# A change to a kernel

A Trainium2 kernel in Tile. Each change is traced through the code before it is run; then its result is given, and at the end why.

## The inputs

From the reference program:

~~~python
D_MODEL = 1024
BATCH = 1
SEQ = 256
DEPTH = 2
N_HEADS_MLA = 8
MLA_QK_NOPE = 64
MLA_QK_ROPE = 32
MLA_V = 64
MLA_Q_RANK = 768
MLA_KV_RANK = 256
MLA_QK = MLA_QK_NOPE + MLA_QK_ROPE
N_HEADS_SB = 8
SB_HEAD = 64
N_HEADS_MOBA = 8
MOBA_HEAD = 64
MOBA_BLOCK = 256
MOBA_TOPK = 3
MOBA_Q_CHUNK = 32
Q_BLOCK = 128
ROPE_THETA = 500000.0
PARTIAL_ROPE_DIM = MOBA_HEAD // 4
D_FF = 4 * D_MODEL
N_BRANCH = 3
EPS = 1e-6
NEG_INF = -1e30
W_MLA = N_HEADS_MLA * MLA_V
W_SB = N_HEADS_SB * SB_HEAD
W_MOBA = N_HEADS_MOBA * MOBA_HEAD
IN_SPLITS = (MLA_Q_RANK, MLA_KV_RANK, MLA_QK_ROPE, 3 * W_SB, 3 * W_MOBA, N_BRANCH * D_MODEL)
D_IN = sum(IN_SPLITS)
SPLIT_POINTS = [int(v) for v in np.cumsum(IN_SPLITS)[:-1]]
HEAD_DIM = 64
FOX_HEADS = 4
NSA_HEADS = 8
NSA_KV_GROUPS = 2
DIL_HEADS = 4
MIX_WIDTH = (FOX_HEADS + NSA_HEADS + DIL_HEADS) * HEAD_DIM
DIL_PATTERNS = ((128, 1), (512, 4), (2048, 16))
ROPE_DIM = HEAD_DIM // 4
CMP_BLOCK = 32
CMP_STRIDE = 16
CMP_HIDDEN = 4 * HEAD_DIM
def setup_inputs(seed=0):
    out = dict(first_inputs(seed))
    for name, value in second_inputs(seed + 1).items():
        if name != "x":
            out[name + "_2"] = value
    return out
def setup_inputs(seed=0):
    import zlib
    import numpy as np
    out = dict(_drawn_inputs(seed))
    spreads = {}
    factors = {'norm1_g': 4.941,
     'norm2_g': 2.817,
     'q_norm_g': 8.0,
     'kv_norm_g': 8.0,
     'b_nsa_gate_2': 22.605,
     'cmp_pos_k_2': 8.0,
     'conv_b_2': 5.143}
    for name, (base, spread) in spreads.items():
        noise = np.random.default_rng([zlib.crc32(name.encode()), seed]).standard_normal(out[name].shape)
        drawn = base * np.exp(spread * noise) if base else spread * noise
        out[name] = __import__('jax').numpy.asarray(drawn.astype(out[name].dtype))
    for name, factor in factors.items():
        out[name] = (out[name] * factor).astype(out[name].dtype)
    return out
~~~

## The kernel

This version passes the check below. Parts that the changes do not touch are left out, as marked.

~~~python
import math
import numpy as np
import concourse.bass as bass
import concourse.tile as tile
from concourse import mybir
F32 = mybir.dt.float32
I32 = mybir.dt.int32
R = mybir.dt.float32r
AF = mybir.ActivationFunctionType
OP = mybir.AluOpType
AX = mybir.AxisListType.X
P = 128
S = 256
D = 1024
# ... lines 15 to 18 left out
def shape_consts():
# ... lines 20 to 46 left out
    first, second = np.concatenate([inv32, inv16] * 2), np.concatenate([inv16] * 2)
# ... lines 48 to 59 left out
class Net:
    def __init__(self, tc, ctx, T, out):
        self.tc, self.nc, self.T, self.out = tc, tc.nc, T, out
        pool = lambda **k: ctx.enter_context(tc.tile_pool(**k))
        self.cp = pool(name="cp", bufs=1)
# ... lines 65 to 83 stand in the diff
        return self.nc.scalar.activation(out, in_, func, **k)
    def tt(self, out, a, b, op):
        return self.nc.vector.tensor_tensor(out, a, b, op=op)
    def ts(self, out, a, s1, op0, s2=None, op1=None):
        if op1 is None:
            return self.nc.vector.tensor_scalar(out, a, s1, None, op0=op0)
        return self.nc.vector.tensor_scalar(out, a, s1, s2, op0=op0, op1=op1)
    def stt(self, out, a, s, b, op0, op1):
        return self.nc.vector.scalar_tensor_tensor(out, a, s, b, op0=op0, op1=op1)
    def mm(self, out, l, r, start, stop):
        self.nc.tensor.matmul(out, l, r, start=start, stop=stop)
    def split(self, H, L, src):
        self.act(H, src)
        self.tt(L, src, H.bitcast(F32), OP.subtract)
    def wload(self, parts, kc, n):
        raw = self.wp.tile([P, kc, n], F32, name=self.nm("wr"), tag="wr", bufs=3)
# ... lines 100 to 129 stand in the diff
        for k0 in range(0, K, step):
            kc = min(step, K - k0)
            w = self.weights(W, k0, kc, c0, n)
            for t in range(2):
                for k in range(kc):
# ... lines 135 to 147 stand in the diff
        cst = cp.tile([P, CONST_W], F32, name="cst", tag="cst")
# ... lines 149 to 151 left out
        self.eps = cp.tile([P, 1], F32, name="eps", tag="eps")
        nc.vector.memset(self.eps, EPS)
        self.one = cp.tile([P, 1], F32, name="one", tag="one")
# ... lines 155 to 160 left out
    def columns(self):
        T, nc = self.T, self.nc
        self.col = {}
        for tag, names in (("col0", ("norm1_g", "norm2_g", "b_ada")),
                           ("col1", ("q_norm_g", "kv_norm_g", "attn_pre_norm_2", "ffn_pre_norm_2"))):
            st = self.g2((P, P))
            at, spans = 0, []
            for n in names:
                m = T[n].shape[0] * T[n].shape[1] // P
# ... lines 170 to 176 stand in the diff
            for n, a, m in spans:
                self.col[n] = [col[:, a + l * m // 2:a + (l + 1) * m // 2] for l in range(2)]
    def rope_tables(self):
        nc, cp = self.nc, self.cp
# ... lines 181 to 183 left out
        for at, n, i0, pos in ((0, 48, 0, "positions"), (96, 16, 48, "positions_2")):
            pi = self.t("posi", [P, 2], I32, 2)
# ... lines 186 to 221 left out
        for name, at, step, s0, c0, half in (("rt0", 0, 48, 0, 24, 16), ("rt1", 0, 48, 16, 40, 8), ("rt2", 96, 16, 0, 8, 8)):
            CS = cp.tile([P, 2, half], F32, name=name + "c", tag=name + "c")
            SN = cp.tile([P, 2, 2, half], F32, name=name + "s", tag=name + "s")
# ... lines 225 to 229 left out
        self.rope_mla, self.rope_mb, self.rope_2 = tabs
    def rope(self, x1, x2, g, tab, t):
        CS, SN, half = tab
        cos = CS[:, t, None, :].to_broadcast([P, g, half])
        nsn = SN[:, t, None, 0, :].to_broadcast([P, g, half])
        sn = SN[:, t, None, 1, :].to_broadcast([P, g, half])
        a = self.t("ropea", [P, g, half], F32, 1)
        b = self.t("ropeb", [P, g, half], F32, 1)
        self.tt(a, x2, nsn, OP.mult)
        self.tt(b, x1, sn, OP.mult)
        self.tt(x1, x1, cos, OP.mult)
        self.tt(x2, x2, cos, OP.mult)
        self.tt(x1, x1, a, OP.add)
        self.tt(x2, x2, b, OP.add)
    def bcast(self, src, n, tag="mod", bufs=2):
        b = (self.b if tag == "bcs" else self.t)(tag, [P, n], F32, bufs)
        self.nc.gpsimd.dma_start(b, src[None, :].to_broadcast([P, n]))
        return b
    def rstd(self, parts, width, junk):
# ... lines 249 to 257 left out
        self.stt(ss[:, 5:6], r, ss[:, 4:5], r, OP.mult, OP.mult)
        self.ts(ss[:, 5:6], ss[:, 5:6], -0.5, OP.mult, 1.5, OP.add)
        self.tt(ss[:, 6:7], ss[:, 5:6], r, OP.mult)
        return ss[:, 6:7]
    def to_hT(self, H, L, src, t, gain, shift=None):
# ... lines 263 to 269 stand in the diff
            for i in range(a, b):
                o, p = h[:, i - a, :], ps[:, (i - a) * P:(i - a + 1) * P]
                g = gain[:, i:i + 1]
                if i % 2:
                    if shift is None:
# ... lines 275 to 281 left out
            sl = (slice(None), slice(a, b), slice(t * P, (t + 1) * P))
            self.split(H[sl], L[sl], h[:, 0:b - a, :])
    def norm_hT(self, gain, shift=None):
        H = self.t("hTh", [P, 8, S], R, 1)
        L = self.t("hTl", [P, 8, S], R, 1)
        for t in range(2):
            xn = self.t("xn", [P, D], F32, 2)
            r = self.rstd([self.x[t]], D, [xn])
            self.ts(xn, self.x[t], r, OP.mult)
# ... lines 291 to 297 stand in the diff
        st = self.t("st", [P, 8], F32, 4)
        sl = (slice(0, P), slice(P, 3 * P))
        for i in range(2):
            self.nc.vector.tensor_tensor_reduce(out=s[:, sl[i]], in0=ps[:, sl[i]], in1=mask[:, sl[i]], scale=1.0,
                                                scalar=3.0e38, op0=OP.add, op1=OP.min, accum_out=st[:, i:i + 1])
        for i in range(2):
            self.act(s[:, sl[i]], s[:, sl[i]], AF.Exp, scale=-1.0, bias=st[:, i:i + 1], accum_out=st[:, 2 + i:3 + i])
        if guard:
            self.ts(st[:, 2:4], st[:, 2:4], 1e-30, OP.max)
        self.nc.vector.reciprocal(st[:, 4:6], st[:, 2:4])
        if rscale is not None:
# ... lines 309 to 315 stand in the diff
        self.act(pT, pt[:, :3 * P])
        return pT
    def av(self, out, v, pT, first, last):
        self.mm(out, v(0), pT[:, 0:S], first, False)
# ... lines 320 to 326 stand in the diff
                pT = self.softmax_heads(qT, kT, mask, rs, guard)
                self.av(o, v, pT, i == 0, i == len(branches) - 1)
        self.split(H[:, chunk, :], L[:, chunk, :], ps[:, 0:S])
    def new_oT(self, n=4):
        return self.b("oTh", [P, n, S], R, 2), self.b("oTl", [P, n, S], R, 2)
    def transpose_rows(self, dst, src, t, scale=None):
# ... lines 333 to 339 stand in the diff
                self.act(dst[i][:, t * P:(t + 1) * P], ps[:, (i - a) * P:(i - a + 1) * P], scale=1.0 if scale is None else scale)
    def c_act(self):
        nc = self.nc
        c8 = self.g2((8, P))
        nc.scalar.dma_start(c8, self.T["c"].rearrange("o (k p) -> (o k) p", p=P))
        e = self.g2((8, P))
        self.act(e, c8, AF.Exp, scale=-1.0)
# ... lines 347 to 386 stand in the diff
            tmp = self.g2()
            self.tt(tmp, acc[h], gate[:, sl], OP.mult)
# ... lines 389 to 395 stand in the diff
        self.tt(zm, ps[:, :3 * P], c["zmask"], OP.add)
        e = self.g2((P, 3 * P))
        self.act(e, zm, AF.Abs)
# ... lines 399 to 405 stand in the diff
        self.tt(zm, zm, rp[:, :3 * P], OP.subtract)
# ... lines 407 to 427 stand in the diff
            else:
                self.tt(e, o, e, OP.mult)
# ... lines 430 to 481 stand in the diff
        for t in range(2):
            xn = self.t("xn", [P, D], F32, 2)
            r = self.rstd([lat[t][:, 0:768]], 768, [xn[:, 0:768]])
            r2 = self.rstd([lat[t][:, 768:1024]], 256, [xn[:, 768:1024]])
            self.ts(xn[:, 0:768], lat[t][:, 0:768], r, OP.mult)
            self.ts(xn[:, 768:1024], lat[t][:, 768:1024], r2, OP.mult)
# ... lines 488 to 495 stand in the diff
                row = self.g2()
# ... lines 497 to 503 stand in the diff
                         pt[0:96, :].rearrange("p (k c) -> p k c", c=P), scale=-1.0 / math.sqrt(96.0))
            self.rows_product(latT, 0, 6, T["w_uq"][l], 384 * part, 384, evac)
        for part in range(2):
            def evac(t, ps, part=part):
                row = self.g2()
                pv = ps.rearrange("p (g d) -> p g d", d=P)
                rv = row[:, 0:384].rearrange("p (g d) -> p g d", d=96)
# ... lines 511 to 562 stand in the diff
            junk = self.t("xn", [P, D], F32, 2)
            r = self.rstd([self.x[t]], D, [junk])
            self.stt(self.x[t], self.x[t], r, g, OP.mult, OP.mult)
    def post_norm(self, acc, g):
        for t in range(2):
            junk = self.t("xn", [P, D], F32, 2)
            r = self.rstd(acc[t], D, [junk[:, 0:512], junk[:, 512:1024]])
            for h in range(2):
                sl = slice(h * 512, (h + 1) * 512)
                tmp = self.g2()
                self.stt(tmp, acc[t][h], r, g[:, sl], OP.mult, OP.mult)
# ... lines 574 to 580 stand in the diff
        k2 = self.b("k2T", [P, 2, S], F32, 1)
        pv = ps.rearrange("p (g c) -> p g c", g=2)
        nc.vector.tensor_copy(k2[0:64], pv[0:64])
        nc.vector.tensor_copy(k2[64:128, :, 0:S - 1], pv[64:128, :, 1:S])
# ... lines 585 to 591 stand in the diff
        win = self.b("win", [P, 16, 32], F32, 1)
        nc.vector.memset(win, 0.0)
        for g in range(2):
            src = k2[:, g, 0:240].rearrange("p (n j) -> p j n", j=16)
            for j0, src in ((0, k2[:, g, 0:240]), (8, k2[:, g, 16:256])):
                sv = src.rearrange("p (n j a) -> p j n a", j=8, a=2)[:, :, :, 0]
                self.tt(win[:, j0:j0 + 8, g * 16:g * 16 + 15], sv,
                        posT[:, j0:j0 + 8, None].to_broadcast([P, 8, 15]), OP.add)
# ... lines 600 to 606 stand in the diff
                j = 8 * u + k
                self.mm(hp[0:32, 0:256], wh[:, j, :], w[k][0], j == 0, False)
                self.mm(hp[0:32, 0:256], wh[:, j, :], w[k][1], False, False)
                self.mm(hp[0:32, 0:256], wl[:, j, :], w[k][0], False, j == 15)
        nc.vector.tensor_copy(win_out, hp[0:32, 0:256])
    def nsa_compressed(self, l, rows_k, rows_v):
        nc, T = self.nc, self.T
# ... lines 614 to 616 left out
        u = self.b("gu", [64, 256], F32, 1)
# ... lines 618 to 629 stand in the diff
        nc.vector.tensor_copy(hT, ps[:, 0:P].rearrange("p (c n) -> p c n", c=2))
        hV = self.b("hidV", [P, 2, P], F32, 1)
        for c in range(2):
            nc.vector.tensor_copy(hV[:, c, :].rearrange("p (i m) -> p i m", i=4),
                                  hT[:, c, None, 32:64].to_broadcast([P, 4, 32]))
        w2 = self.b("w2", [P, 2, 2, 64], F32, 1)
        nc.gpsimd.dma_start(w2[:, 0], T["cmp_w2_k_2"][l].rearrange("(c p) d -> p c d", p=P))
# ... lines 637 to 649 stand in the diff
        self.tt(vb, vp[:, None, 0:64].to_broadcast([P, 8, 64]), self.c["hblk"][:, :, None].to_broadcast([P, 8, 64]), OP.mult)
        return kc, vb
# ... lines 652 to 660 stand in the diff
        gates = self.b("gates", [P, 2, 24], F32, 1)
        kcr, vcr = [None, None], [None, None]
        def evac_q(t, ps):
            row = self.g2()
            self.act(row.rearrange("p (i g d) -> p g i d", i=4, g=2), ps.rearrange("p (g i d) -> p g i d", g=2, i=4))
            rv = row.rearrange("p (g d) -> p g d", d=64)
            self.rope(rv[:, :, 0:8], rv[:, :, 8:16], 8, tab, t)
            self.transpose_rows([nq[:, i, :] for i in range(4)], row, t, -0.125)
        def evac_kv(t, ps):
            kr = self.b("kcr", [P, 2, 2, 64], F32, 2)
            vr = self.b("vcr", [P, 2, 2, 64], F32, 2)
            row = self.g2()
            self.act(row[:, 0:512], ps)
            rv = row.rearrange("p (g d) -> p g d", d=64)
# ... lines 675 to 683 left out
        def evac_w(t, ps):
            row = self.g2()
            self.act(row[:, 0:280], ps)
            rv = row[:, 0:128].rearrange("p (g d) -> p g d", d=64)
# ... lines 688 to 691 left out
            self.tt(gt, row[:, 256:280], bg, OP.add)
            self.act(gt, gt, AF.Exp, scale=-1.0)
            self.ts(gt, gt, 1.0, OP.add)
            nc.vector.reciprocal(gt, gt)
# ... lines 696 to 704 stand in the diff
        sc = self.b("sc", [P, 2, 8, 16], F32, 1)
# ... lines 706 to 716 left out
        self.act(sc, sc, AF.Exp, scale=-1.0)
# ... lines 718 to 723 left out
        for t in range(2):
            self.tt(rd[:, t].rearrange("p (i g) -> p i g", g=2), rd[:, t].rearrange("p (i g) -> p i g", g=2),
# ... lines 726 to 738 stand in the diff
                h = 4 * j + i
                self.mm(o, vb[:, 2 * i + j, :], pcT, True, False)
                for b in range(2):
                    gs = gates.rearrange("p t (h b) -> p t h b", b=3)[:, :, h, 1 + b]
# ... lines 743 to 753 stand in the diff
            self.act(v_n[:, t, 256:512], ps[:, 0:256])
            self.tt(lf[:, t, :], ps[:, 256:260], bf, OP.add)
        self.rows_product(hT, 0, 8, W, 512, 260, evac_f)
# ... lines 757 to 759 left out
        self.act(la, la, AF.Exp, scale=-1.0)
# ... lines 761 to 773 stand in the diff
                h, r = 2 * i + j, slice(64 * j, 64 * j + 64)
# ... lines 775 to 780 stand in the diff
            rv = row.rearrange("p (g d) -> p g d", d=64)
            self.rope(rv[:, :, 0:8], rv[:, :, 8:16], 8, tab, t)
            self.transpose_rows([fqk[:, 4 + i, :] for i in range(2)], row[:, 0:256], t, -0.125)
# ... lines 784 to 794 stand in the diff
            a = order[n]
            if 2 <= a < 6:
                parts = [(slice(64 * j, 64 * j + 64),
                          Wo[256 + 256 * j + 64 * (a - 2):256 + 256 * j + 64 * a, :].rearrange("(k p) c -> p k c", p=64))
                         for j in range(2)]
# ... lines 800 to 810 stand in the diff
            if half == 0:
                nc.gpsimd.dma_start(cr, T["conv_w_2"][l, 0:2].rearrange("j (c p) -> (j c) p", p=P))
# ... lines 813 to 824 stand in the diff
                u = ps[:, m * S:(m + 1) * S]
                ch = chunk + m
                self.act(d, u, AF.Identity, scale=cw[:, 2, ch:ch + 1], bias=cw[:, 3, ch:ch + 1])
                self.stt(d[:, 1:S], u[:, 0:S - 1], cw[:, 1, ch:ch + 1], d[:, 1:S], OP.mult, OP.add)
                self.stt(d[:, 2:S], u[:, 0:S - 2], cw[:, 0, ch:ch + 1], d[:, 2:S], OP.mult, OP.add)
# ... lines 830 to 852 stand in the diff
            self.nc.sync.dma_start(self.out[0, t * P:(t + 1) * P, :], self.x[t])
def network(tc, T, out, layers1=(0, 1), final=True, layers2=(0, 1)):
    from contextlib import ExitStack
    with ExitStack() as ctx:
        n = Net(tc, ctx, T, out)
        n.setup()
        if layers1:
# ... lines 860 to 869 stand in the diff
        with tc.tile_pool(name="b2", bufs=1) as n.bp:
# ... lines 871 to 883 left out
    arrays, T = {}, {}
# ... lines 885 to 887 left out
        T[name] = nc.dram_tensor(f"in_{name}_dram", a.shape, mybir.dt.from_np(a.dtype), kind="ExternalInput").ap()
# ... lines 889 to 896 left out
~~~

## The check

Each version is built for the chip and then run in the instruction-level simulator with its race detector on. The run must end, and the outputs must be finite and agree with the reference within bounds. A version can fail by a data race, a semaphore race, a deadlock, NaN or inf, wrong values, a read of memory that it has not written, or a refusal by the build. The simulator fills memory that was never written with NaN and refuses most reads of bytes that still belong to an earlier tile. Tile gives a tile its slot at its first write; tiles of one tag take their slots in the order in which the code first writes them, while other ready work may be reordered; a deadlock over slots is found when the kernel is built. The race detector takes semaphore waits and drains, with what follows from them, as order. Queue order serves between TensorE's matmuls and transposes, except in the row-tile case below; on another engine it does not order a compute instruction's write after an earlier compute instruction's read, whatever the distance. It also counts as data races, when nothing orders them, two engines on one PSUM bank and 32-partition quadrant, reads included; two matmuls from different row tiles of one tiling mode into one bank and quadrant; and two Pool instructions in which different Q7 cores both read or both write the same 16 partitions, the cores being counted from each operand's start partition. A wait on an engine's compute instruction covers its earlier compute instructions. Most reads of SBUF or PSUM bytes last written under another tensor's name are refused, padding included.

## Change 1, to the kernel above

~~~diff
--- before.py
+++ after.py
@@ -65,19 +65,22 @@
         self.wp = pool(name="wp", bufs=3)
         self.sp = pool(name="sp", bufs=2)
         self.bp = None
+        self.phase = "init"
+        self.nw = 4
+        self.mods, self.todo = {}, []
         self.pp = pool(name="pp", bufs=4, space=bass.MemoryType.PSUM)
         self.n = 0
     def nm(self, s):
         self.n += 1
-        return f"{s}_{self.n}"
+        return f"{s}.{self.phase}_{self.n}"
     def t(self, tag, shape, dt=F32, bufs=2):
         return self.sp.tile(list(shape), dt, name=self.nm(tag), tag=tag, bufs=bufs)
     def b(self, tag, shape, dt=F32, bufs=1):
         return self.bp.tile(list(shape), dt, name=self.nm(tag), tag=tag, bufs=bufs)
     def g2(self, shape=(P, 512), dt=F32):
         return self.sp.tile(list(shape), dt, name=self.nm("g2"), tag="g2", bufs=8)
-    def ps(self):
-        return self.pp.tile([P, 512], F32, name=self.nm("ps"), tag="ps", bufs=4)
+    def at(self):
+        return self.pp.tile([P, 512], F32, name=self.nm("at"), tag="at", bufs=4)
     def acc(self):
         return self.pp.tile([P, 512], F32, name=self.nm("acc"), tag="acc", bufs=4)
     def act(self, out, in_, func=AF.Copy, **k):
@@ -100,30 +103,36 @@
         for sl, ap in parts:
             self.nc.sync.dma_start(raw[sl], ap)
         return raw
+    def granule(self, raw):
+        shape = [P] + list(raw.shape[1:])
+        H = self.wp.tile(shape, R, name=self.nm("wh"), tag="wh", bufs=self.nw)
+        L = self.wp.tile(shape, R, name=self.nm("wl"), tag="wl", bufs=self.nw)
+        self.split(H, L, raw)
+        return H, L
     def wsplit(self, raw, kc, n):
         out = []
         step = max(1, 1024 // n)
         for a in range(0, kc, step):
             m = min(step, kc - a)
-            H = self.wp.tile([P, m, n], R, name=self.nm("wh"), tag="wh", bufs=4)
-            L = self.wp.tile([P, m, n], R, name=self.nm("wl"), tag="wl", bufs=4)
-            self.split(H, L, raw[:, a:a + m, :])
+            H, L = self.granule(raw[:, a:a + m, :])
             out += [(H[:, i, :], L[:, i, :]) for i in range(m)]
         return out
+    def piece(self, W, k0, kc, c0, n):
+        src = W[k0 * P:(k0 + kc) * P, c0:c0 + n].rearrange("(k p) c -> p k c", p=P)
+        return self.wload([(slice(0, P), src)], kc, n)
     def weights(self, W, k0, kc, c0, n):
-        src = W[k0 * P:(k0 + kc) * P, c0:c0 + n].rearrange("(k p) c -> p k c", p=P)
-        return self.wsplit(self.wload([(slice(0, P), src)], kc, n), kc, n)
+        return self.wsplit(self.piece(W, k0, kc, c0, n), kc, n)
     def mm3_rows(self, out, x, xk, w, wk, n, t, first, last, c0=0):
         xs = slice(t * P, (t + 1) * P)
         (xh, xl), (wh, wl) = x, w[wk]
         self.mm(out, xh[:, xk, xs], wh[:, c0:c0 + n], first, False)
         self.mm(out, xh[:, xk, xs], wl[:, c0:c0 + n], False, False)
         self.mm(out, xl[:, xk, xs], wh[:, c0:c0 + n], False, last)
-    def mm3_cols(self, out, x, xk, w, wk, c0, first, last):
-        (xh, xl), (wh, wl) = x, w[wk]
-        self.mm(out, wh[:, c0:c0 + P], xh[:, xk, :], first, False)
-        self.mm(out, wh[:, c0:c0 + P], xl[:, xk, :], False, False)
-        self.mm(out, wl[:, c0:c0 + P], xh[:, xk, :], False, last)
+    def mm3_cols(self, out, x, xk, w, wk, first, last):
+        (xh, xl), (wh, wl) = x, w
+        self.mm(out, wh[:, wk, :], xh[:, xk, :], first, False)
+        self.mm(out, wh[:, wk, :], xl[:, xk, :], False, False)
+        self.mm(out, wl[:, wk, :], xh[:, xk, :], False, last)
     def rows_product(self, x, x0, K, W, c0, n, evac):
         step = 4 if n > 256 else 8
         ps = [self.acc() for _ in range(2)]
@@ -135,13 +144,21 @@
                     self.mm3_rows(ps[t][:, :n], x, x0 + k0 + k, w, k, n, t, k0 + k == 0, k0 + k == K - 1)
         for t in range(2):
             evac(t, ps[t][:, :n])
-    def cols_product(self, x, W, c0, evac, psum=None):
-        w = self.weights(W, 0, 8, c0, 256)
+    def cols_product(self, x, K, W, c0, psum=None):
+        raw = self.piece(W, 0, K, c0, 256)
         ps = (psum or self.acc)()
         for m in range(2):
-            for k in range(8):
-                self.mm3_cols(ps[:, m * S:(m + 1) * S], x, k, w, k, m * P, k == 0, k == 7)
-        evac(ps)
+            w = self.granule(raw[:, :, m * P:(m + 1) * P])
+            for k in range(K):
+                self.mm3_cols(ps[:, m * S:(m + 1) * S], x, k, w, k, k == 0, k == K - 1)
+        return ps
+    def out_product(self, acc, x, xk, w, first, last):
+        for k in range(len(w)):
+            for t in range(2):
+                for h in range(2):
+                    self.mm3_rows(acc[t][h], x, xk + k, w, k, 512, t, first and k == 0, last and k == len(w) - 1, h * 512)
+    def new_acc(self):
+        return [[self.acc() for _ in range(2)] for _ in range(2)]
     def setup(self):
         nc, cp = self.nc, self.cp
         nc.scalar.preload_act_table_set("natural_log_exp_and_others")
@@ -170,7 +187,7 @@
                 nc.gpsimd.dma_start(st[at:at + m, :], T[n].rearrange("l (k p) -> (l k) p", p=P))
                 spans.append((n, at, m))
                 at += m
-            ps = self.ps()
+            ps = self.at()
             nc.tensor.transpose(ps[:, 0:at], st[0:at, :], self.ident[0:at, 0:at])
             col = self.cp.tile([P, at], F32, name=tag, tag=tag)
             nc.vector.tensor_copy(col, ps[:, 0:at])
@@ -263,7 +280,7 @@
         n = src.shape[1] // P
         for a in range(0, n, 4):
             b = min(n, a + 4)
-            ps = self.ps()
+            ps = self.at()
             h = self.g2((P, 4, P))
             for i in range(a, b):
                 self.nc.tensor.transpose(ps[:, (i - a) * P:(i - a + 1) * P], src[:, i * P:(i + 1) * P], self.ident)
@@ -291,7 +308,7 @@
             self.to_hT(H, L, xn, t, gain, shift)
         return H, L
     def softmax_heads(self, qT, kT, mask, rscale=None, guard=False):
-        ps = self.ps()
+        ps = self.at()
         self.mm(ps[:, 0:P], qT[:, 0:P], kT[:, 0:P], True, True)
         self.mm(ps[:, P:3 * P], qT[:, P:S], kT, True, True)
         s = self.t("s", [P, 3 * P], F32, 3)
@@ -309,7 +326,7 @@
             self.tt(st[:, 4:6], st[:, 4:6], rscale, OP.mult)
         for i in range(2):
             self.ts(s[:, sl[i]], s[:, sl[i]], st[:, 4 + i:5 + i], OP.mult)
-        pt = self.ps()
+        pt = self.at()
         for i in range(3):
             self.nc.tensor.transpose(pt[:, i * P:(i + 1) * P], s[:, i * P:(i + 1) * P], self.ident)
         pT = self.t("pT", [P, 3 * P], F32, 2)
@@ -320,7 +337,7 @@
         self.mm(out[:, P:S], v(1), pT[:, S:3 * P], False, last)
     def attend(self, heads, oT, chunk):
         H, L = oT
-        ps = self.ps()
+        ps = self.at()
         for j, branches in enumerate(heads):
             o = ps[64 * j:64 * j + 64, 0:S]
             for i, (qT, kT, mask, v, rs, guard) in enumerate(branches):
@@ -333,7 +350,7 @@
         n = len(dst)
         for a in range(0, n, 4):
             b = min(n, a + 4)
-            ps = self.ps()
+            ps = self.acc()
             for i in range(a, b):
                 self.nc.tensor.transpose(ps[:, (i - a) * P:(i - a + 1) * P], src[:, i * P:(i + 1) * P], self.ident)
             for i in range(a, b):
@@ -347,40 +364,40 @@
         self.ts(e, e, 1.0, OP.add)
         nc.vector.reciprocal(e, e)
         self.tt(c8, c8, e, OP.mult)
-        ps = self.ps()
+        ps = self.at()
         nc.tensor.transpose(ps[:, 0:8], c8, self.ident[0:8, 0:8])
         crep = self.cp.tile([P, 8, 32], F32, name="crep", tag="crep")
         nc.vector.memset(crep, 0.0)
         nc.vector.tensor_copy(crep[:, :, 0], ps[:, 0:8])
         self.crep = crep
-    def ada(self, l, j, rows=False):
-        W = self.T["w_ada"][l]
-        out = self.bcast(self.T["b_ada"][l, j * D:(j + 1) * D], D) if rows else self.t("modc", [P, 8], F32, 8)
-        for h in range(2):
+    def want(self, l, j, rows=False, gain=None):
+        T, cell = self.T, {}
+        def half(h, psum):
+            if not cell:
+                cell["o"] = self.bcast(T["b_ada"][l, j * D:(j + 1) * D], D) if rows else self.t("modc", [P, 8], F32, 8)
+                self.mods[l, j] = cell["o"]
+            out = cell["o"]
             c0 = j * D + h * 512
-            ps = self.ps()
+            ps = psum()
             for k0 in (0, 4):
-                src = W[k0 * P:(k0 + 4) * P, c0:c0 + 512].rearrange("(k p) c -> p k c", p=P)
-                raw = self.wload([(slice(0, P), src)], 4, 512)
+                raw = self.piece(T["w_ada"][l], k0, 4, c0, 512)
                 for g in range(4):
                     self.mm(ps[32 * g:32 * g + 32, :], self.crep[:, k0 + g, :], raw[:, g, :], k0 == 0, k0 == 4)
             part = self.g2()
             self.act(part, ps)
-            o = self.ps()
+            o = psum()
             if rows:
                 self.mm(o, self.c["quad"], part, True, True)
                 sl = slice(h * 512, (h + 1) * 512)
                 self.tt(out[:, sl], out[:, sl], o, OP.add)
-            else:
-                for i in range(4):
-                    self.mm(o[:, i:i + 1], part[:, i * P:(i + 1) * P], self.c["quad"][:, 0:1], True, True)
-                at = 8 * j + 4 * h
-                self.tt(out[:, 4 * h:4 * h + 4], o[:, 0:4], self.col["b_ada"][l][:, at:at + 4], OP.add)
-        return out
-    def ada_gain(self, l, j, gain):
-        s = self.ada(l, j)
-        self.stt(s, s, 1.0, gain, OP.add, OP.mult)
-        return s
+                return
+            for i in range(4):
+                self.mm(o[:, i:i + 1], part[:, i * P:(i + 1) * P], self.c["quad"][:, 0:1], True, True)
+            at, sl = 8 * j + 4 * h, slice(4 * h, 4 * h + 4)
+            self.tt(out[:, sl], o[:, 0:4], self.col["b_ada"][l][:, at:at + 4], OP.add)
+            if gain is not None:
+                self.stt(out[:, sl], out[:, sl], 1.0, self.col[gain][l][:, sl], OP.add, OP.mult)
+        self.todo += [lambda p: half(0, p), lambda p: half(1, p)]
     def residual_gate(self, t, acc, gate):
         for h in range(2):
             sl = slice(h * 512, (h + 1) * 512)
@@ -389,7 +406,7 @@
             self.tt(self.x[t][:, sl], self.x[t][:, sl], tmp, OP.add)
     def stick_head(self, qT, kT, v, out):
         c = self.c
-        ps = self.ps()
+        ps = self.at()
         self.mm(ps[:, 0:S], kT[:, 0:P], qT, True, True)
         self.mm(ps[:, S:3 * P], kT[:, P:S], qT[:, P:S], True, True)
         zm = self.t("s", [P, 3 * P], F32, 3)
@@ -399,7 +416,7 @@
         self.act(e, e, AF.Exp, scale=-1.0)
         self.act(e, e, AF.Ln, bias=self.one)
         self.stt(e, zm, 0.0, e, OP.max, OP.add)
-        rp = self.ps()
+        rp = self.at()
         self.mm(rp[:, 0:S], c["tri"], e[:, 0:S], True, False)
         self.mm(rp[:, P:S], c["upper"][:, P:S], e[:, S:3 * P], False, True)
         self.mm(rp[:, S:3 * P], c["tri"], e[:, S:3 * P], True, True)
@@ -407,21 +424,12 @@
         aT = self.t("pT", [P, 3 * P], F32, 2)
         self.act(aT, zm, AF.Exp)
         self.av(out, v, aT, True, True)
-    def branch_merge(self, l, hT, gc, oT, W, merged, first, on_pair=None):
+    def branch_merge(self, l, hT, gc, oT, W, merged, first, psum, on_pair=None):
         for i in range(4):
-            z = []
-            self.cols_product(hT, self.T["w_in"][l], gc + i * 256, z.append, self.ps)
-            z = z[0]
+            z = self.cols_product(hT, 8, self.T["w_in"][l], gc + i * 256, psum)
             e = self.g2()
-            self.act(e, z, AF.Exp, scale=-1.0)
-            self.ts(e, e, 1e18, OP.min)
-            self.act(e, e, AF.Ln, bias=self.one)
-            self.act(e, e, AF.Exp, scale=-1.0)
-            w = self.weights(W, 0, 4, i * 256, 256)
-            o = self.ps()
-            for m in range(2):
-                for k in range(4):
-                    self.mm3_cols(o[:, m * S:(m + 1) * S], oT, k, w, k, m * P, k == 0, k == 3)
+            self.sigmoid(e, z)
+            o = self.cols_product(oT, 4, W, i * 256, psum)
             dst = merged[:, 2 * i:2 * i + 2, :].rearrange("p a b -> p (a b)")
             if first:
                 self.tt(dst, o, e, OP.mult)
@@ -430,52 +438,38 @@
                 self.tt(dst, dst, e, OP.add)
             if on_pair is not None:
                 on_pair(i, dst)
-    def block1_layer(self, l):
+    def sigmoid(self, e, z):
+        self.act(e, z, AF.Exp, scale=-1.0)
+        self.ts(e, e, 1e18, OP.min)
+        self.act(e, e, AF.Ln, bias=self.one[0:e.shape[0]])
+        self.act(e, e, AF.Exp, scale=-1.0)
+    def fill(self, n=1, psum=None):
+        for _ in range(n):
+            if self.todo:
+                ph, self.phase = self.phase, "ada"
+                self.todo.pop(0)(psum or self.acc)
+                self.phase = ph
+    def block1_layer(self, l, bp):
         nc, T = self.nc, self.T
+        self.bp = bp
         W = T["w_in"][l]
-        B1 = self.ada(l, 0)
-        A1 = self.ada_gain(l, 1, self.col["norm1_g"][l])
+        B1, A1 = self.mods[l, 0], self.mods[l, 1]
+        self.phase = "n1"
         hT = self.norm_hT(A1, B1)
         vt = lambda: self.b("v", [P, 2, 512], F32, 3)
-        qk = self.b("qkT", [P, 8, S], F32, self.nqk)
-        for i in range(4):
-            def evac(ps, i=i):
-                d = qk[:, 2 * i:2 * i + 2, :].rearrange("p a b -> p (a b)")
-                self.act(d, ps, scale=0.125 if i < 2 else 1.0)
-            self.cols_product(hT, W, 1056 + i * 256, evac)
-        v_sb = vt()
-        self.rows_product(hT, 0, 8, W, 2080, 512, lambda t, ps: self.act(v_sb[:, t, :], ps))
-        o_sb = self.new_oT()
-        for i in range(4):
-            ps = self.ps()
-            for j in range(2):
-                h, r = 2 * i + j, slice(64 * j, 64 * j + 64)
-                self.stick_head(qk[r, i, :], qk[r, 4 + i, :], lambda t, h=h: v_sb[:, t, h * 64:h * 64 + 64], ps[r, 0:S])
-            self.split(o_sb[0][:, i, :], o_sb[1][:, i, :], ps[:, 0:S])
-        qkm = self.b("qkT", [P, 8, S], F32, self.nqk)
-        for part in range(2):
-            def evac(t, ps, part=part):
-                row = self.g2()
-                self.act(row, ps)
-                rv = row.rearrange("p (g d) -> p g d", d=64)
-                self.rope(rv[:, :, 0:8], rv[:, :, 8:16], 8, self.rope_mb, t)
-                self.transpose_rows([qkm[:, 4 * part + i, :] for i in range(4)], row, t, -0.125 if part == 0 else None)
-            self.rows_product(hT, 0, 8, W, 2592 + 512 * part, 512, evac)
-        v_mb = vt()
-        self.rows_product(hT, 0, 8, W, 3616, 512, lambda t, ps: self.act(v_mb[:, t, :], ps))
-        o_mb = self.new_oT()
-        cm = self.c["cmask"]
-        for i in range(4):
-            self.attend([[(qkm[64 * j:64 * j + 64, i, :], qkm[64 * j:64 * j + 64, 4 + i, :], cm,
-                           lambda t, h=2 * i + j: v_mb[:, t, h * 64:h * 64 + 64], None, False)] for j in range(2)], o_mb, i)
-        merged = self.b("merged", [P, 8, S], F32, 1)
-        self.branch_merge(l, hT, 5152, o_sb, T["w_o_sb"][l], merged, True)
+        self.want(l, 2, True)
+        self.want(l, 3)
+        self.want(l, 4, gain="norm2_g")
+        if l == 0:
+            self.want(1, 0)
+            self.want(1, 1, gain="norm1_g")
+        self.phase = "lap"
         lat = [self.b("lat", [P, 1056], F32, 2) for _ in range(2)]
         for i in range(3):
             self.rows_product(hT, 0, 8, W, i * 352, 352,
                               lambda t, ps, i=i: self.act(lat[t][:, i * 352:(i + 1) * 352], ps))
-        lh = self.b("qkT", [P, 8, S], R, self.nqk)
-        ll = self.b("qkT", [P, 8, S], R, self.nqk)
+        lh = self.b("qkT", [P, 8, S], R, 4)
+        ll = self.b("qkT", [P, 8, S], R, 4)
         gq = self.b("gq", [P, 8], F32, 2)
         nc.vector.tensor_copy(gq[:, 0:6], self.col["q_norm_g"][l])
         nc.vector.tensor_copy(gq[:, 6:8], self.col["kv_norm_g"][l])
@@ -488,8 +482,18 @@
             self.to_hT(lh, ll, xn, t, gq)
             self.rope(lat[t][:, None, 1024:1040], lat[t][:, None, 1040:1056], 1, self.rope_mla, t)
         latT = (lh, ll)
-        qT = self.b("qkT", [P, 8, S], F32, self.nqk)
-        kT = self.b("qkT", [P, 8, S], F32, self.nqk)
+        self.phase = "sbp"
+        v_sb = vt()
+        self.rows_product(hT, 0, 8, W, 2080, 512, lambda t, ps: self.act(v_sb[:, t, :], ps))
+        self.fill()
+        qk = self.b("qkT", [P, 8, S], F32, 4)
+        for i in range(4):
+            ps = self.cols_product(hT, 8, W, 1056 + i * 256)
+            self.act(qk[:, 2 * i:2 * i + 2, :].rearrange("p a b -> p (a b)"), ps, scale=0.125 if i < 2 else 1.0)
+        self.fill()
+        self.phase = "lap"
+        qT = self.b("qkT", [P, 8, S], F32, 4)
+        kT = self.b("qkT", [P, 8, S], F32, 4)
         v_la = vt()
         for part in range(2):
             def evac(t, ps, part=part):
@@ -497,7 +501,7 @@
                 self.act(row[:, 0:384], ps)
                 rv = row[:, 0:384].rearrange("p (g d) -> p g d", d=96)
                 self.rope(rv[:, :, 64:80], rv[:, :, 80:96], 4, self.rope_mla, t)
-                pt = self.ps()
+                pt = self.acc()
                 for i in range(4):
                     nc.tensor.transpose(pt[0:96, i * P:(i + 1) * P], rv[:, i, :], self.ident)
                 self.act(qT[0:96, 4 * part:4 * part + 4, t * P:(t + 1) * P],
@@ -511,52 +515,83 @@
                 self.act(rv[:, :, 0:64], pv[:, :, 0:64])
                 nc.vector.tensor_copy(rv[:, :, 64:96], lat[t][:, None, 1024:1056].to_broadcast([P, 4, 32]))
                 self.act(v_la[:, t, 256 * part:256 * part + 256].rearrange("p (g d) -> p g d", d=64), pv[:, :, 64:128])
-                pt = self.ps()
+                pt = self.acc()
                 for i in range(4):
                     nc.tensor.transpose(pt[0:96, i * P:(i + 1) * P], rv[:, i, :], self.ident)
                 self.act(kT[0:96, 4 * part:4 * part + 4, t * P:(t + 1) * P],
                          pt[0:96, :].rearrange("p (k c) -> p k c", c=P))
             self.rows_product(latT, 6, 2, T["w_ukv"][l], 512 * part, 512, evac)
+        self.phase = "sba"
+        o_sb = self.new_oT()
+        for i in range(4):
+            ps = self.at()
+            for j in range(2):
+                h, r = 2 * i + j, slice(64 * j, 64 * j + 64)
+                self.stick_head(qk[r, i, :], qk[r, 4 + i, :], lambda t, h=h: v_sb[:, t, h * 64:h * 64 + 64], ps[r, 0:S])
+            self.split(o_sb[0][:, i, :], o_sb[1][:, i, :], ps[:, 0:S])
+        self.phase = "mbp"
+        v_mb = vt()
+        self.rows_product(hT, 0, 8, W, 3616, 512, lambda t, ps: self.act(v_mb[:, t, :], ps))
+        self.fill()
+        qkm = self.b("qkT", [P, 8, S], F32, 4)
+        for part in range(2):
+            def evac(t, ps, part=part):
+                row = self.g2()
+                self.act(row, ps)
+                rv = row.rearrange("p (g d) -> p g d", d=64)
+                self.rope(rv[:, :, 0:8], rv[:, :, 8:16], 8, self.rope_mb, t)
+                self.transpose_rows([qkm[:, 4 * part + i, :] for i in range(4)], row, t, -0.125 if part == 0 else None)
+            self.rows_product(hT, 0, 8, W, 2592 + 512 * part, 512, evac)
+            self.fill()
+        cm = self.c["cmask"]
+        self.phase = "laa"
         o_la = self.new_oT()
         for i in range(4):
             self.attend([[(qT[0:96, 2 * i + j, :], kT[0:96, 2 * i + j, :], cm,
                            lambda t, h=2 * i + j: v_la[:, t, h * 64:h * 64 + 64], None, False)] for j in range(2)], o_la, i)
-        self.branch_merge(l, hT, 6176, o_mb, T["w_o_moba"][l], merged, False)
-        gate1 = self.ada(l, 2, True)
-        B2 = self.ada(l, 3)
-        A2 = self.ada_gain(l, 4, self.col["norm2_g"][l])
-        acc = [[self.acc() for _ in range(2)] for _ in range(2)]
+        self.phase = "mg1"
+        merged = self.b("merged", [P, 8, S], F32, 1)
+        self.branch_merge(l, hT, 5152, o_sb, T["w_o_sb"][l], merged, True, self.acc)
+        self.fill(2)
+        self.phase = "mba"
+        o_mb = self.new_oT()
+        for i in range(4):
+            self.attend([[(qkm[64 * j:64 * j + 64, i, :], qkm[64 * j:64 * j + 64, 4 + i, :], cm,
+                           lambda t, h=2 * i + j: v_mb[:, t, h * 64:h * 64 + 64], None, False)] for j in range(2)], o_mb, i)
+        self.phase = "mg2"
+        self.branch_merge(l, hT, 4128, o_la, T["w_o_mla"][l], merged, False, self.acc)
+        self.fill(20)
+        self.phase = "wout"
+        gate1 = self.mods[l, 2]
+        acc = self.new_acc()
         def out_pair(i, dst):
             mh = self.g2((P, 2, S), R)
             ml = self.g2((P, 2, S), R)
             self.split(mh.rearrange("p a b -> p (a b)"), ml.rearrange("p a b -> p (a b)"), dst)
-            w = self.weights(T["w_out"][l], 2 * i, 2, 0, D)
-            for t in range(2):
-                for k in range(2):
-                    for h in range(2):
-                        self.mm3_rows(acc[t][h], (mh, ml), k, w, k, 512, t, i == 0 and k == 0, i == 3 and k == 1, h * 512)
-        self.branch_merge(l, hT, 4128, o_la, T["w_o_mla"][l], merged, False, out_pair)
+            self.out_product(acc, (mh, ml), 0, self.weights(T["w_out"][l], 2 * i, 2, 0, D), i == 0, i == 3)
+        self.branch_merge(l, hT, 6176, o_mb, T["w_o_moba"][l], merged, False, self.at, out_pair)
         for t in range(2):
             self.residual_gate(t, acc[t], gate1)
-        gate2 = self.ada(l, 5, True)
-        hT = self.norm_hT(A2, B2)
-        acc = [[self.acc() for _ in range(2)] for _ in range(2)]
+    def block1_ffn(self, l):
+        T = self.T
+        self.want(l, 5, True)
+        self.phase = "n2"
+        hT = self.norm_hT(self.mods[l, 4], self.mods[l, 3])
+        self.phase = "ff"
+        acc = self.new_acc()
         for i in range(16):
-            z = []
-            self.cols_product(hT, T["w_ff1"][l], i * 256, z.append, self.ps)
+            z = self.cols_product(hT, 8, T["w_ff1"][l], i * 256, self.at)
             u = self.g2()
-            self.act(u, z[0], AF.Relu)
+            self.act(u, z, AF.Relu)
             self.tt(u, u, u, OP.mult)
             fh = self.g2((P, 2, S), R)
             fl = self.g2((P, 2, S), R)
             self.split(fh.rearrange("p a b -> p (a b)"), fl.rearrange("p a b -> p (a b)"), u)
-            w = self.weights(T["w_ff2"][l], 2 * i, 2, 0, D)
-            for t in range(2):
-                for k in range(2):
-                    for h in range(2):
-                        self.mm3_rows(acc[t][h], (fh, fl), k, w, k, 512, t, i == 0 and k == 0, i == 15 and k == 1, h * 512)
-        for t in range(2):
-            self.residual_gate(t, acc[t], gate2)
+            self.out_product(acc, (fh, fl), 0, self.weights(T["w_ff2"][l], 2 * i, 2, 0, D), i == 0, i == 15)
+            if i in (4, 8):
+                self.fill(1, self.at)
+        for t in range(2):
+            self.residual_gate(t, acc[t], self.mods[l, 5])
     def final_norm(self):
         g = self.bcast(self.T["final_norm_g"], D)
         for t in range(2):
@@ -574,7 +609,7 @@
                 self.tt(self.x[t][:, sl], self.x[t][:, sl], tmp, OP.add)
     def compress(self, l, kv, row, pos, w1, win_out):
         nc = self.nc
-        ps = self.ps()
+        ps = self.at()
         for g in range(2):
             for t in range(2):
                 nc.tensor.transpose(ps[:, g * S + t * P:g * S + (t + 1) * P], row[t][:, g * P:(g + 1) * P], self.ident)
@@ -585,7 +620,7 @@
         nc.vector.memset(k2[64:128, :, S - 1:S], 0.0)
         posr = self.b("posr", [16, P], F32, 1)
         nc.gpsimd.dma_start(posr, pos.rearrange("(j a) d -> j (a d)", a=2))
-        pp = self.ps()
+        pp = self.at()
         nc.tensor.transpose(pp[:, 0:16], posr, self.ident[0:16, 0:16])
         posT = self.b("posT", [P, 16], F32, 1)
         nc.vector.tensor_copy(posT, pp[:, 0:16])
@@ -600,7 +635,7 @@
         wh = self.b("winh", [P, 16, 32], R, 1)
         wl = self.b("winl", [P, 16, 32], R, 1)
         self.split(wh, wl, win)
-        hp = self.ps()
+        hp = self.at()
         for u in range(2):
             w = self.weights(w1, 8 * u, 8, 0, 256)
             for k in range(8):
@@ -618,12 +653,10 @@
         self.tt(u, hid, hid, OP.mult)
         self.ts(u, u, 0.044715, OP.mult, 1.0, OP.add)
         self.tt(u, u, hid, OP.mult)
-        self.act(u, u, AF.Exp, scale=-2.0 * math.sqrt(2.0 / math.pi))
-        self.ts(u, u, 1e18, OP.min)
-        self.act(u, u, AF.Ln, bias=self.one[0:64])
-        self.act(u, u, AF.Exp, scale=-1.0)
+        self.ts(u, u, 2.0 * math.sqrt(2.0 / math.pi), OP.mult)
+        self.sigmoid(u, u)
         self.tt(hid, hid, u, OP.mult)
-        ps = self.ps()
+        ps = self.at()
         for c in range(2):
             nc.tensor.transpose(ps[:, c * 64:c * 64 + 64], hid[:, c * P:(c + 1) * P], self.ident[0:64, 0:64])
         hT = self.b("hidT", [P, 2, 64], F32, 1)
@@ -637,13 +670,13 @@
         nc.gpsimd.dma_start(w2[:, 1], T["cmp_w2_v_2"][l].rearrange("(c p) d -> p c d", p=P))
         kc = self.b("kcb", [P, 32], F32, 1)
         nc.vector.memset(kc, 0.0)
-        kp = self.ps()
+        kp = self.at()
         for g in range(2):
             o = kp[64 * g:64 * g + 64, 0:16]
             for c in range(2):
                 self.mm(o, w2[:, 0, c, :], hT[:, c, 16 * g:16 * g + 16], c == 0, c == 1)
             nc.vector.tensor_copy(kc[64 * g:64 * g + 64, 16 * g:16 * g + 16], o)
-        vp = self.ps()
+        vp = self.at()
         for c in range(2):
             self.mm(vp[:, 0:64], hV[:, c, :], w2[:, 1, c, :], c == 0, c == 1)
         vb = self.b("vcb", [P, 8, 64], F32, 1)
@@ -652,9 +685,11 @@
     def block2_layer(self, l):
         nc, T = self.nc, self.T
         W = T["w_in_2"][l]
+        self.phase = "n3"
         hT = self.norm_hT(self.col["attn_pre_norm_2"][l])
         c = self.c
         tab = self.rope_2
+        self.phase = "nsp"
         nq = self.b("qkT", [P, 8, S], F32, self.nqk)
         v_n = self.b("v", [P, 2, 512], F32, 2)
         v_d = self.b("v", [P, 2, 512], F32, 2)
@@ -696,9 +731,10 @@
         self.rows_product(hT, 0, 8, W, 772, 512, evac_q)
         self.rows_product(hT, 0, 8, W, 1284, 512, evac_kv)
         self.rows_product(hT, 0, 8, W, 1796, 280, evac_w)
+        self.phase = "nsc"
         mix = self.b("mixh", [P, 8, S], R, 1), self.b("mixl", [P, 8, S], R, 1)
         kc, vb = self.nsa_compressed(l, kcr, vcr)
-        sp = self.ps()
+        sp = self.at()
         for t in range(2):
             for i in range(4):
                 self.mm(sp[:, t * P + i * 32:t * P + i * 32 + 32], nq[:, i, t * P:(t + 1) * P], kc, True, True)
@@ -726,13 +762,14 @@
                     gv[:, t, :, :, 0], OP.mult)
         self.tt(sc.rearrange("p t h n -> p (t h) n"), sc.rearrange("p t h n -> p (t h) n"),
                 rd.rearrange("p t h -> p (t h)")[:, :, None].to_broadcast([P, 16, 16]), OP.mult)
-        pp = self.ps()
+        pp = self.at()
         for t in range(2):
             nc.tensor.transpose(pp[:, t * P:(t + 1) * P], sc[:, t].rearrange("p h n -> p (h n)"), self.ident)
         pcT = self.b("pcT", [P, S], F32, 1)
         self.act(pcT, pp[:, 0:S])
+        self.phase = "nsa"
         for i in range(4):
-            ps = self.ps()
+            ps = self.at()
             for j in range(2):
                 o = ps[64 * j:64 * j + 64, 0:S]
                 r = slice(64 * j, 64 * j + 64)
@@ -743,11 +780,11 @@
                     pT = self.softmax_heads(nq[r, i, :], nq[r, 4 + b, :], c["cmask"], gs, True)
                     self.av(o, lambda t: v_n[:, t, 128 * b + 64 * j:128 * b + 64 * j + 64], pT, False, b == 1)
             self.split(mix[0][:, 2 + i, :], mix[1][:, 2 + i, :], ps[:, 0:S])
+        self.phase = "fxp"
         fqk = self.b("qkT", [P, 8, S], F32, self.nqk)
         for i in range(2):
-            def evac(ps, i=i):
-                self.act(fqk[:, 2 * i:2 * i + 2, :].rearrange("p a b -> p (a b)"), ps, scale=-0.125 if i == 0 else 1.0)
-            self.cols_product(hT, W, i * 256, evac)
+            ps = self.cols_product(hT, 8, W, i * 256)
+            self.act(fqk[:, 2 * i:2 * i + 2, :].rearrange("p a b -> p (a b)"), ps, scale=-0.125 if i == 0 else 1.0)
         bf = self.bcast(T["b_forget_2"][l], 4, "bcs", 2)
         lf = self.b("lf", [P, 2, 4], F32, 1)
         def evac_f(t, ps):
@@ -761,13 +798,14 @@
         self.act(la, la, AF.Ln, bias=self.one)
         self.stt(lf2, lf2, 0.0, la, OP.min, OP.subtract)
         def fox_mask(h):
-            cp = self.ps()
+            cp = self.at()
             self.mm(cp[:, 0:S], lf[:, 0, h:h + 1].to_broadcast([P, P]), c["upper"], True, False)
             self.mm(cp[:, P:S], lf[:, 1, h:h + 1].to_broadcast([P, P]), c["upper"][:, 0:P], False, True)
             m = self.g2((P, 3 * P))
             self.tt(m[:, 0:P], cp[:, 0:P], c["cmask"][:, 0:P], OP.add)
             self.tt(m[:, P:3 * P], cp[:, 0:S], c["cmask"][:, P:3 * P], OP.add)
             return m
+        self.phase = "fxa"
         for i in range(2):
             heads = []
             for j in range(2):
@@ -775,6 +813,7 @@
                 heads.append([(fqk[r, i, :], fqk[r, 2 + i, :], fox_mask(h),
                                lambda t, h=h: v_n[:, t, 256 + h * 64:320 + h * 64], None, True)])
             self.attend(heads, mix, i)
+        self.phase = "dip"
         def evac_d(t, ps):
             row = self.g2()
             self.act(row, ps)
@@ -784,11 +823,13 @@
             self.transpose_rows([fqk[:, 6 + i, :] for i in range(2)], row[:, 256:512], t)
         self.rows_product(hT, 0, 8, W, 2076, 512, evac_d)
         self.rows_product(hT, 0, 8, W, 2588, 256, lambda t, ps: self.act(v_d[:, t, 0:256], ps))
+        self.phase = "dia"
         for i in range(2):
             self.attend([[(fqk[64 * j:64 * j + 64, 4 + i, :], fqk[64 * j:64 * j + 64, 6 + i, :], c["dmask"],
                            lambda t, h=2 * i + j: v_d[:, t, h * 64:h * 64 + 64], None, True)] for j in range(2)], mix, 6 + i)
+        self.phase = "wo2"
         pg = self.bcast(T["attn_post_norm_2"][l], D)
-        acc = [[self.acc() for _ in range(2)] for _ in range(2)]
+        acc = self.new_acc()
         Wo = T["w_out_2"][l]
         order = [2, 3, 4, 5, 0, 1, 6, 7]
         for n in range(0, 8, 2):
@@ -800,11 +841,9 @@
                 w = self.wsplit(self.wload(parts, 2, D), 2, D)
             else:
                 w = self.weights(Wo, a, 2, 0, D)
-            for t in range(2):
-                for k in range(2):
-                    for h in range(2):
-                        self.mm3_rows(acc[t][h], mix, a + k, w, k, 512, t, n == 0 and k == 0, n == 6 and k == 1, h * 512)
+            self.out_product(acc, mix, a, w, n == 0, n == 6)
         self.post_norm(acc, pg)
+        self.phase = "cw"
         cw = self.b("cw", [P, 4, 44], F32, 1)
         for half in range(2):
             cr = self.b("cr", [88, P], F32, 1)
@@ -813,12 +852,14 @@
             else:
                 nc.gpsimd.dma_start(cr[0:44], T["conv_w_2"][l, 2].rearrange("(c p) -> c p", p=P))
                 nc.gpsimd.dma_start(cr[44:88], T["conv_b_2"][l].rearrange("(c p) -> c p", p=P))
-            ps = self.ps()
+            ps = self.at()
             nc.tensor.transpose(ps[:, 0:88], cr, self.ident[0:88, 0:88])
             nc.vector.tensor_copy(cw[:, 2 * half:2 * half + 2, :].rearrange("p a b -> p (a b)"), ps[:, 0:88])
+        self.phase = "n4"
         hT = self.norm_hT(self.col["ffn_pre_norm_2"][l])
         pg = self.bcast(T["ffn_post_norm_2"][l], D)
-        acc = [[self.acc() for _ in range(2)] for _ in range(2)]
+        acc = self.new_acc()
+        self.phase = "ff2"
         def conv(dst, ps, chunk):
             for m in range(2):
                 d = dst[:, m * S:(m + 1) * S]
@@ -830,23 +871,16 @@
         for i in range(11):
             ca = self.g2()
             cb = self.g2()
-            self.cols_product(hT, T["w_up_2"][l], i * 256, lambda ps: conv(ca, ps, 2 * i), self.ps)
-            self.cols_product(hT, T["w_up_2"][l], 2816 + i * 256, lambda ps: conv(cb, ps, 22 + 2 * i), self.ps)
+            conv(ca, self.cols_product(hT, 8, T["w_up_2"][l], i * 256, self.at), 2 * i)
+            conv(cb, self.cols_product(hT, 8, T["w_up_2"][l], 2816 + i * 256, self.at), 22 + 2 * i)
             e = self.g2()
-            self.act(e, ca, AF.Exp, scale=-1.0)
-            self.ts(e, e, 1e18, OP.min)
-            self.act(e, e, AF.Ln, bias=self.one)
-            self.act(e, e, AF.Exp, scale=-1.0)
+            self.sigmoid(e, ca)
             self.tt(ca, ca, cb, OP.mult)
             self.tt(ca, ca, e, OP.mult)
             fh = self.g2((P, 2, S), R)
             fl = self.g2((P, 2, S), R)
             self.split(fh.rearrange("p a b -> p (a b)"), fl.rearrange("p a b -> p (a b)"), ca)
-            w = self.weights(T["w_down_2"][l], 2 * i, 2, 0, D)
-            for t in range(2):
-                for k in range(2):
-                    for h in range(2):
-                        self.mm3_rows(acc[t][h], (fh, fl), k, w, k, 512, t, i == 0 and k == 0, i == 10 and k == 1, h * 512)
+            self.out_product(acc, (fh, fl), 0, self.weights(T["w_down_2"][l], 2 * i, 2, 0, D), i == 0, i == 10)
         self.post_norm(acc, pg)
     def store(self):
         for t in range(2):
@@ -860,10 +894,14 @@
             n.c_act()
         n.rope_tables()
         n.columns()
-        n.nqk = 4
-        with tc.tile_pool(name="b1", bufs=1) as n.bp:
-            for l in layers1:
-                n.block1_layer(l)
+        for l in layers1:
+            if (l, 0) not in n.mods:
+                n.want(l, 0)
+                n.want(l, 1, gain="norm1_g")
+                n.fill(4)
+            with tc.tile_pool(name="b1", bufs=1) as bp:
+                n.block1_layer(l, bp)
+            n.block1_ffn(l)
         if final:
             n.final_norm()
         n.nqk = 2
~~~

### Trace

1. Hunks in diff order.
   - `__init__`: `phase`, `nw = 4`, `mods`, `todo`; names gain a phase; PSUM tag "ps" becomes "at" (4 slots), "acc" stays at 4.
   - `granule`, `wsplit`, `piece`, `weights`, `mm3_cols`: tags "wr", "wh", "wl".
   - `cols_product`: returns its tile and splits weights per output half `m`. `out_product`, `new_acc`: the four-accumulator product.
   - `columns`, `to_hT`, `softmax_heads`, `attend`, `stick_head`: "at". `transpose_rows`: "acc".
   - `want` and `fill` replace `ada` and `ada_gain`: tags "mod" (2), "modc" (8), "wr", "g2".
   - `branch_merge`: takes a `psum` argument; `sigmoid`: factored out.
   - `block1_layer`: phases reordered over tags "qkT" (4), "v" (3), "oTh"/"oTl" (2). `block1_ffn` is separate.
   - Block 2: renames, `sigmoid`, `out_product`; GELU scaling moved to VectorE.
   - `network`: pool "b1" opened once per layer.

2. Weight granules. `raw` is `[P, K, 256]`, and `granule(raw[:, :, m * P:(m + 1) * P])` gives shape `[P, K, 128]`. For K=8 that is 1024 fp32, or 4096 bytes, equal to the old 4 x 256 granule; K=4 is half. `mm3_cols` reads `wh[:, wk, :]`, 128 columns, with `wk` from 0 to K-1, all written by `split(H, L, raw)`. Trip m=0 writes columns 0:256, m=1 writes 256:512. Does the `start` of m=1 destroy m=0? The Trainium skill's PSUM page says that `first_mm` clears written bits over the bank and not data. Group 0 has its last matmul at k=K-1 before group 1 starts, so its sums stay.

3. `out_product`. For n=1024 `step` is 1, so `w` has two entries. The order is now k, t, h. Each of four accumulators is its own bank, starts at `first and k == 0` and stops at `last and k == len(w) - 1`. Block 1: i=0 and i=3; ffn: 0 and 15; block 2: n=0 and 6, i=0 and 10. Each starts and ends once.

4. Modulation queue, layer 0. `network` calls `want(0,0)` and `want(0,1)`, four halves, and `fill(4)` empties them. `block1_layer` queues (0,2), (0,3), (0,4), (1,0), (1,1): ten halves. Fills are 1 after `v_sb`, 1 after `qk`, 1 after `v_mb`, 2 in the `part` loop, 2 after mg1: seven. `fill(20)` takes the other three before `gate1 = self.mods[l, 2]`. Layer 1 finds `(1, 0)` in `mods` and queues six; all are taken by the same fills. The ffn queues two halves for (l,5), taken at `i in (4, 8)`, before `self.mods[l, 5]` is read.
   Does a lambda capture the wrong l or j? Each `want` call has its own `cell` and arguments, so no.
   Values: half h writes `out[:, 4h:4h+4]` from the `b_ada` column 8j+4h, then applies (1+s)*gain. Both halves together reproduce the former result. `norm_hT(self.mods[l, 4], self.mods[l, 3])` gives gain then shift, as A2 and B2 did.

5. Slots for modulation. "modc" receives eight tiles in all: (0,0), (0,1), (0,3), (0,4), (1,0), (1,1), (1,3), (1,4), for 8 slots. "mod" receives (0,2), (0,5), (1,2), (1,5), then later broadcasts. (1,2) needs the slot of (0,2), whose last reader is layer 0's `residual_gate`; that precedes it. No cycle.

6. PSUM slots. In the final merge `new_acc` holds all four "acc" slots, and the merge is passed `self.at`. In the ffn all four are held, and products and `self.fill(1, self.at)` use "at". `fill()` elsewhere runs with no accumulator open. `transpose_rows` and the `pt = self.acc()` lines run inside `rows_product`, which holds two; pt of t=0 and t=1 are the third and fourth. `evac_d` takes two per t: the fifth and sixth need slots of earlier ones, which the `act(row, ps)` of each t or the evacuating `act` free. No call of `transpose_rows` falls inside an open `new_acc`.

7. "qkT", 4 slots, is the sharpest suspicion. First writes run lh, ll, qk, qT, kT, qkm. kT is a fifth tile while lh, ll, qk and qT are all live in program order. Does kT wait for ever? Its first write is the `act(kT[0:96, ...])` in `evac` of part 0, with `latT` still needed by part 1. Part 1's matmuls read lh and ll and need two "acc" slots plus weights. Part 0's ps0 and ps1 are emptied by writes to `rv` and `v_la`, neither depending on kT. Only pt0 and pt1 stay held, two of four slots.
   So part 1's ps0 and ps1 get the other two. Its matmuls have no dependence on kT, so they are ready work and may be ordered ahead. They are the last readers of lh and ll, and their slots then come free for kT.

8. Checking for a second block on that route. The "g2" rows of part 0 are released after the transposes, which go to pt and not to kT; eight slots serve. "wr", "wh" and "wl" for part 1 depend on no kT write. For qkm a second release route exists as well: `stick_head` reads `qk`, `v_sb` and constants, with tags "at", "s", "pT", "g2" and `o_sb`. qkm then takes the slot of ll or of qk, both released by work independent of qkm. No cycle remains, given that other ready work may pass a blocked write.

9. Other pools. "v": v_sb, v_la, v_mb, three tiles for three slots. "oTh": o_sb, o_la, then o_mb, which needs o_sb's slot; mg1 reads o_sb fully before `o_mb` is first written. "lat" has two. The tags and sizes of "b1" are unchanged, so no space sum grows. Merge order is sb, mla, moba with columns 5152, 4128, 6176 and matching weights; only the last calls `out_pair`, on finished pairs.

10. Pool lifetime. "b1" closes before `block1_ffn`. Are its tiles read afterwards? The ffn reads `self.mods` and `hT` from `sp`, `acc` from `pp` and `self.x`; none is in "b1". In the second opening, `v`, `lat` and `merged` are written in full before reading; qT and kT are written and read only at `[0:96]`.

11. `sigmoid`. `self.one[0:e.shape[0]]` is 128 rows in merges and 64 for `u`, matching `self.one[0:64]` before. The GELU factor is now positive on VectorE, followed by `scale=-1.0`; the sign is the same. The clamp at 1e18 stays before Ln. Operands are SBUF or a single PSUM input on ScalarE, legal by the Trainium skill's PSUM page.

12. Renames. Every printed `self.ps()` is replaced; local `at` in `columns` does not shadow the method `self.at`. Left-out lines cannot be examined for a remaining call.

13. Weighing. No wrong index, unfilled modulation or unwritten read was found. The riskiest new access is the first write of kT with four "qkT" tiles live; it closes by `self.rows_product(latT, 6, 2, T["w_ukv"][l], 512 * part, 512, evac)` in part 1, whose matmuls can run and free lh and ll. The forecast is a pass, with a slot deadlock as the remaining risk.

Verdict before the run: it passes the check (chance of passing: 82 in 100).

### Result

The version passed the check.

## Why change 1 passed

A near version deadlocked:

~~~text
DeadlockException: Deadlock detected!
Tile mod.ada_1577_9185 (needed by I-9186, InstDMACopy from kernel.py::263) is waiting for a slot of tag 'mod' of pool 'sp' (bufs=2); all of that tag's slots are held by mod.ada_734_4186, mod.ada_989_5807.
Tile acc.ada_735_4188 (needed by I-4191, InstMatmult from kernel.py::97) is waiting for a slot of tag 'acc' of pool 'pp' (bufs=4); all of that tag's slots are held by acc.ff_660_3682, acc.ff_661_3683, acc.ff_662_3684, acc.ff_663_3685.
Tile wr.ff_777_4472 (needed by I-4473, InstDMACopy from kernel.py::104) is waiting for a slot of tag 'wr' of pool 'wp' (bufs=3); all of that tag's slots are held by wr.ada_736_4189, wr.ada_737_4195, wr.ff_768_4406.
[cut]
~~~

From that version to this one:

~~~diff
--- before.py
+++ after.py
@@ -373,5 +373,5 @@
     def want(self, l, j, rows=False, gain=None):
         T, cell = self.T, {}
-        def half(h):
+        def half(h, psum):
             if not cell:
                 cell["o"] = self.bcast(T["b_ada"][l, j * D:(j + 1) * D], D) if rows else self.t("modc", [P, 8], F32, 8)
@@ -379,5 +379,5 @@
             out = cell["o"]
             c0 = j * D + h * 512
-            ps = self.acc()
+            ps = psum()
             for k0 in (0, 4):
                 raw = self.piece(T["w_ada"][l], k0, 4, c0, 512)
@@ -386,5 +386,5 @@
             part = self.g2()
             self.act(part, ps)
-            o = self.acc()
+            o = psum()
             if rows:
                 self.mm(o, self.c["quad"], part, True, True)
@@ -398,5 +398,5 @@
             if gain is not None:
                 self.stt(out[:, sl], out[:, sl], 1.0, self.col[gain][l][:, sl], OP.add, OP.mult)
-        self.todo += [lambda: half(0), lambda: half(1)]
+        self.todo += [lambda p: half(0, p), lambda p: half(1, p)]
     def residual_gate(self, t, acc, gate):
         for h in range(2):
@@ -444,9 +444,9 @@
         self.act(e, e, AF.Ln, bias=self.one[0:e.shape[0]])
         self.act(e, e, AF.Exp, scale=-1.0)
-    def fill(self, n=1):
+    def fill(self, n=1, psum=None):
         for _ in range(n):
             if self.todo:
                 ph, self.phase = self.phase, "ada"
-                self.todo.pop(0)()
+                self.todo.pop(0)(psum or self.acc)
                 self.phase = ph
     def block1_layer(self, l, bp):
@@ -590,5 +590,5 @@
             self.out_product(acc, (fh, fl), 0, self.weights(T["w_ff2"][l], 2 * i, 2, 0, D), i == 0, i == 15)
             if i in (4, 8):
-                self.fill()
+                self.fill(1, self.at)
         for t in range(2):
             self.residual_gate(t, acc[t], self.mods[l, 5])
~~~

The easiest place to break is the modulation half taken inside `block1_ffn`. There `acc = self.new_acc()` holds all four "acc" slots until `residual_gate`, after trip 15. `self.fill(1, self.at)` at `i in (4, 8)` therefore draws `ps = psum()` and `o = psum()` from "at". Each ffn trip puts only one short-lived tile `z` there, soon read by the Relu, so the four "at" slots turn over. All other fills run with no four-accumulator set open.

The near version's `ps = self.acc()` asked for a fifth "acc" tile. Its message says so: `acc.ada_735_4188`, needed by an InstMatmult, waits while `acc.ff_660_3682` to `acc.ff_663_3685` hold every slot. The stuck half has already loaded `wr.ada_736_4189` and `wr.ada_737_4195`, two of three "wr" slots, which only its own matmuls release. `wr.ff_777_4472` also waits for a slot, but "acc" stays held in any case: it is freed by `residual_gate`, which reads `self.mods[l, 5]`, and the stuck half has to produce that. Why `wr.ff_768_4406` stays held lies in the cut part. The "mod" wait is likely a consequence.

The deciding rule, four slots per tag and a wait until one is freed, comes from the code's `bufs=4` and the message.

The fifth "qkT" tile, kT, is a separate risk. Part 1's matmuls on `latT` need no kT, so lh and ll can be freed.

On a chip. No chip run of this version is shown, and a pass in the simulator leaves that open.

The trace in hindsight. The forecast was right. Step 6 decided it: in the ffn all four "acc" slots are held and the fill uses "at", which is what the near version lacked. The fill counts recount: seven, then three of ten halves left; six in layer 1; eight "modc" tiles for eight slots. Step 13 ranked kT's wait as riskiest; the near version broke at step 6's place instead, though kT's wait is real and its closing argument holds. Step 7 leans on reordering of ready work, and the pass settles that doubt for the build. Step 12 rested on left-out lines; the pass settles that no stale `self.ps()` call is reached.

To carry over. When filler work is interleaved into a loop that keeps all slots of a PSUM tag open across its trips, check that every tile the filler draws comes from a tag that has a slot free of the loop, or slots that turn over inside it. Check also which shared input slots, such as weight loads, a stalled filler would keep.
